# A change to a kernel

A Trainium2 kernel in Tile. Each change is traced through the code before it is run; then its result is given, and at the end why.

## The inputs

From the reference program:

~~~python
D_MODEL = 2048
BATCH = 1
SEQ = 256
DEPTH = 1
HEAD_DIM = 128
ATTN_GROUPS = ((128, 1), (512, 4), (2048, 16))
HEADS_PER_GROUP = 4
N_ATTN_HEADS = HEADS_PER_GROUP * len(ATTN_GROUPS)
ATTN_WIDTH = N_ATTN_HEADS * HEAD_DIM
ATTN_OUT_WIDTH = HEADS_PER_GROUP * HEAD_DIM
ROPE_THETA = 10000.0
POOL_WINDOWS = (2, 4, 8, 16)
POOL_GROUP_DIM = D_MODEL // 8
POOL_WIDTH = len(POOL_WINDOWS) * POOL_GROUP_DIM
N_MEM = 256
MEM_HEADS = 4
MEM_HEAD_DIM = D_MODEL // 8
MEM_WIDTH = MEM_HEADS * MEM_HEAD_DIM
N_BRANCHES = 3
IN_COLS = POOL_WIDTH + 3 * ATTN_WIDTH + MEM_WIDTH + N_BRANCHES * D_MODEL
D_FF = 5632
EPS = 1e-6
NEG = -1e30
kernel_name = "hybrid_gated_pool_dilated_mem_encoder"
_drawn_inputs = setup_inputs
def setup_inputs(seed: int = 0) -> dict:
    key = jax.random.key(seed)
    ks = iter(jax.random.split(key, 32))
    L = DEPTH
    def w(shape, fan_in):
        return jax.random.normal(next(ks), shape, jnp.float32) * fan_in ** -0.5
    def gain(shape):
        return 1.0 + 0.02 * jax.random.normal(next(ks), shape, jnp.float32)
    return {
        "x": jax.random.normal(next(ks), (BATCH, SEQ, D_MODEL), jnp.float32),
        "mem": jax.random.normal(next(ks), (BATCH, N_MEM, D_MODEL), jnp.float32),
        "positions": jnp.broadcast_to(jnp.arange(SEQ, dtype=jnp.int32), (BATCH, SEQ)),
        "ffn1_norm": gain((L, D_MODEL)),
        "ffn1_w_gate": w((L, D_MODEL, D_FF), D_MODEL),
        "ffn1_w_up": w((L, D_MODEL, D_FF), D_MODEL),
        "ffn1_w_down": w((L, D_FF, D_MODEL), D_FF),
        "mix_norm": gain((L, D_MODEL)),
        "w_in": w((L, D_MODEL, IN_COLS), D_MODEL),
        "b_gate": 0.01 * jax.random.normal(next(ks), (L, N_BRANCHES * D_MODEL), jnp.float32),
        "pool_w": w((L, len(POOL_WINDOWS), POOL_GROUP_DIM, POOL_GROUP_DIM), POOL_GROUP_DIM),
        "pool_scale": gain((L, POOL_WIDTH)),
        "mem_norm": gain((L, D_MODEL)),
        "w_mem_kv": w((L, D_MODEL, 2 * MEM_WIDTH), D_MODEL),
        "w_up_pool": w((L, POOL_WIDTH, D_MODEL), POOL_WIDTH),
        "w_up_attn": w((L, ATTN_OUT_WIDTH, D_MODEL), ATTN_OUT_WIDTH),
        "w_up_mem": w((L, MEM_WIDTH, D_MODEL), MEM_WIDTH),
        "w_out": w((L, D_MODEL, D_MODEL), D_MODEL),
        "ffn2_norm": gain((L, D_MODEL)),
        "ffn2_w_gate": w((L, D_MODEL, D_FF), D_MODEL),
        "ffn2_w_up": w((L, D_MODEL, D_FF), D_MODEL),
        "ffn2_w_down": w((L, D_FF, D_MODEL), D_FF),
        "final_norm": gain((D_MODEL,)),
    }
def setup_inputs(seed=0):
    import zlib
    import numpy as np
    out = dict(_drawn_inputs(seed))
    spreads = {}
    factors = {'ffn1_norm': 6.409,
     'mix_norm': 5.801,
     'b_gate': 35.837,
     'pool_scale': 20.088,
     'mem_norm': 35.058,
     'ffn2_norm': 25.261,
     'final_norm': 21.102}
    for name, (base, spread) in spreads.items():
        noise = np.random.default_rng([zlib.crc32(name.encode()), seed]).standard_normal(out[name].shape)
        drawn = base * np.exp(spread * noise) if base else spread * noise
        out[name] = __import__('jax').numpy.asarray(drawn.astype(out[name].dtype))
    for name, factor in factors.items():
        out[name] = (out[name] * factor).astype(out[name].dtype)
    return out
~~~

## The kernel

This version passes the check below. Parts that the changes do not touch are left out, as marked.

~~~python
from contextlib import ExitStack
import numpy as np
import concourse.bass as bass
import concourse.tile as tile
from concourse import mybir
from concourse._compat import with_exitstack
F32 = mybir.dt.float32
F32R = mybir.dt.float32r
BF16 = mybir.dt.bfloat16
I32 = mybir.dt.int32
AF = mybir.ActivationFunctionType
ALU = mybir.AluOpType
AX = mybir.AxisListType
P = 128
S = 256
T = S // P
D = 2048
KB = D // P
DFF = 5632
CW = 512
NCH = D // CW
EPS = 1e-6
NEG = -1e30
HEADS = 4
GROUPS = ((128, 1), (512, 4), (2048, 16))
WINDOWS = (2, 4, 8, 16)
POOLW = 1024
ATTNW = 1536
MEMW = 1024
C_Q = POOLW
C_K = C_Q + ATTNW
C_V = C_K + ATTNW
C_M = C_V + ATTNW
C_G = C_M + MEMW
ROUND = 1.5 * 2.0 ** 23
ROUND_FAR = 1.5 * 2.0 ** 33
WARM = 9
SPREAD = 32
SEVEN = (0, 2, 4, 6)
QUARTERS = {3: (0,), 4: (1,), 5: (2,), 6: (3,)}
STEPS = (0, 1, *sum((((c, c + 1), c + 2) for c in range(9)), ()), (9, 11))
def turn_parts():
    from fractions import Fraction
    pi = Fraction(
        314159265358979323846264338327950288419716939937510582097494459230781640628620899,
        10 ** 80,
    )
    rest = 1 / (2 * pi)
    parts = []
    for bits in (14, 26, 38, 50, 62):
        n = int(rest * 2 ** bits)
        parts.append(float(n) / 2.0 ** bits)
        rest -= Fraction(n, 2 ** bits)
    return parts
@with_exitstack
def tile_encoder_layer(ctx: ExitStack, tc: tile.TileContext, a: dict, out: bass.AP):
    nc = tc.nc
    sb = ctx.enter_context(tc.tile_pool(name="sb", bufs=1))
    ps = ctx.enter_context(tc.tile_pool(name="ps", bufs=1, space=bass.MemoryType.PSUM))
    count = [0]
    def nm(s):
        count[0] += 1
        return f"{s}{count[0]}"
    def slot(shape, dtype=F32, name="slot"):
        return sb.tile(shape, dtype, tag="slot", bufs=14, name=nm(name))
    def lslot():
        return slot([P, 2, 4, S], F32R, "lhs")
    def tmp(shape, name="tmp", dtype=F32):
        return sb.tile(shape, dtype, tag="tmp", bufs=4, name=nm(name))
    def half_tmp(shape, dtype, name):
        return sb.tile(shape, dtype, tag="half", bufs=2, name=nm(name))
    def small(shape, name="sm"):
        return sb.tile(shape, F32, tag="small", bufs=10, name=nm(name))
    def psum(i, shape, name="bank"):
        return ps.tile(shape, F32, tag=f"p{i}", bufs=1, name=nm(name))
    turn = {"acc": 0, "bank": 0}
    def acc_banks(sets=((0, 1), (2, 3))):
        turn["acc"] += 1
        return [psum(i, [P, CW], "acc") for i in sets[turn["acc"] % len(sets)]]
    def bank(shape, among=(4, 5, 6, 7)):
        turn["bank"] += 1
        return psum(among[turn["bank"] % len(among)], shape)
    def split(hi, lo, src, scale=None):
        if scale is None:
            nc.scalar.activation(hi, src, AF.Copy)
            nc.vector.tensor_sub(lo, src, hi.bitcast(F32))
        else:
            nc.scalar.activation(hi, src, AF.Copy, scale=scale)
            nc.vector.scalar_tensor_tensor(lo, src, scale, hi.bitcast(F32), op0=ALU.mult, op1=ALU.subtract)
    def operands():
        return [sb.tile([P, 2, CW], F32R, tag=tag, bufs=4, name=nm(tag)) for tag in ("wh", "wl")]
    def kept(wf, n):
        halves = [operands() for _ in range(2)]
        for i, (wh, wl) in enumerate(halves):
            m = min(2, n - 2 * i)
            split(wh[:, :m], wl[:, :m], wf[:, 2 * i : 2 * i + m])
        return halves
    def weights(w, row, col):
        wf = sb.tile([P, 4, CW], F32, tag="wf", bufs=3, name=nm("wf"))
        nc.sync.dma_start(out=wf, in_=w[col // CW, row // CW].rearrange("p (k c) -> p k c", k=4))
        return kept(wf, 4)
    def pair_weights(w, cols, j, seven, piece=2, beside=()):
        wf = sb.tile([P, 4, CW], F32, tag="wf", bufs=3, name=nm("wf"))
        beside = list(beside)
        halves = [operands() for _ in range(2)] if piece < 2 else None
        for n in range(2):
            block = w[n][cols[n] // CW, j // 2].rearrange("p (k c) -> p k c", k=4)
            for k in range(0, 2, piece):
                if beside:
                    beside.pop(0)()
                r = slice(2 * n + k, 2 * n + k + piece)
                nc.sync.dma_start(out=wf[:, r], in_=block[:, 2 * (j % 2) + k : 2 * (j % 2) + k + piece])
                if piece < 2:
                    wh, wl = halves[n]
                    split(wh[:, k : k + 1], wl[:, k : k + 1], wf[:, r])
        if not seven:
            return halves or kept(wf, 4)
        sums = slot([P, 4, CW], F32, "sums")
        nc.vector.tensor_add(sums[:, 0:2], wf[:, 1:3], wf[:, 3:4].to_broadcast([P, 2, CW]))
        nc.vector.tensor_add(sums[:, 2], sums[:, 0], wf[:, 2])
        nc.vector.tensor_add(sums[:, 3], sums[:, 2], wf[:, 0])
        th, tl = slot([P, 4, CW], F32R, "sumsh"), slot([P, 4, CW], F32R, "sumsl")
        for r in (slice(0, 2), slice(2, 4)):
            nc.scalar.activation(th[:, r], sums[:, r], AF.Copy)
            nc.vector.tensor_sub(tl[:, r], sums[:, r], th[:, r].bitcast(F32))
        return *kept(wf, 3), (th, tl)
    later = []
    pending = set()
    def queue(*work, soon=False):
        later.extend((f, soon) for f in work)
    def pop(ticks):
        due = max([k + 1 for k, (_, soon) in enumerate(later) if soon], default=0)
        n = max(-(-due // ticks), -(-len(later) // SPREAD))
        for _ in range(min(n, len(later))):
            later.pop(0)[0]()
    def flush():
        while later:
            later.pop(0)[0]()
    def gemm(lhs, w, row, col, last=False, sets=((0, 1), (2, 3))):
        parts = acc_banks(sets)
        n = 4 * len(lhs)
        order = []
        for kb in range(0, n, 4):
            order += [[(kb + k, t) for t in range(T)] for k in range(4)]
        if last:
            tail = sum(order[-6:], [])
            order = order[:-6] + [[x for x in tail if x[1] == t] for t in range(T)]
        W = {}
        for pairs in order:
            for kb, t in pairs:
                if kb // 4 not in W:
                    W[kb // 4] = weights(w, row + kb * P, col)
                L = lhs[kb // 4]
                if t == 0 and kb % 4 == 0 and id(L) in pending:
                    flush()
                if t == 0 and kb:
                    pop(n - kb)
                wh, wl = W[kb // 4][kb // 2 % 2]
                k = kb % 4
                hi = L[:, 0, k, t * P : (t + 1) * P]
                lo = L[:, 1, k, t * P : (t + 1) * P]
                nc.tensor.matmul(parts[t], lo, wh[:, k % 2], start=kb == 0, stop=False)
                nc.tensor.matmul(parts[t], hi, wh[:, k % 2], start=False, stop=False)
                nc.tensor.matmul(parts[t], hi, wl[:, k % 2], start=False, stop=kb == n - 1)
        return parts
    SEVEN_PRODUCTS = {
        "q1": (2, 1), "q7": (5, 5), "q5": (4, 4), "q6": (6, 6), "q2": (0, 0), "q4": (1, 7), "q3": (7, 2),
    }
    EIGHT_PRODUCTS = {"q2": (0, 0), "q4": (1, 0), "q3": (0, 1), "q8": (1, 1)}
    BANK = {"q1": 0, "q6": 1, "q7": 2, "q5": 3, "q2": 4, "q4": 5, "q3": 6, "q8": 7}
    def pair_gemm(lhs, w, cols, order, sevens, out, after_seven=(), before=None, pieces=None):
        pop(1)
        Q = {}
        def product(q, lhsh, lhsl, wh, wl, first, final):
            if q not in Q:
                Q[q] = psum(BANK[q], [P, CW], q)
            nc.tensor.matmul(Q[q], lhsl, wh, start=first, stop=False)
            nc.tensor.matmul(Q[q], lhsh, wh, start=False, stop=False)
            nc.tensor.matmul(Q[q], lhsh, wl, start=False, stop=final)
        def block(W, b):
            wh, wl = W[min(b // 2, 2)]
            i = b - 4 if b >= 4 else b % 2
            return wh[:, i], wl[:, i]
        def left_block(j, k, t):
            has, L = lhs[j]
            if has:
                return L[:, 0, 2 * k + t], L[:, 1, 2 * k + t]
            tile, half = L
            tok = slice(t * P, (t + 1) * P)
            return tile[:, 0, 2 * half + k, tok], tile[:, 1, 2 * half + k, tok]
        def steps(j, W):
            if j in sevens:
                L = lhs[j][1]
                for q, (i, b) in SEVEN_PRODUCTS.items():
                    yield q, (L[:, 0, i], L[:, 1, i]), block(W, b)
            else:
                for q, (t, n) in EIGHT_PRODUCTS.items():
                    for k in range(2):
                        yield q, left_block(j, k, t), block(W, 2 * n + k)
        total = {q: 0 for q in BANK}
        for j in order:
            if j in sevens:
                for q in SEVEN_PRODUCTS:
                    total[q] += 1
            else:
                for q in EIGHT_PRODUCTS:
                    total[q] += 2
        uses = {q: 0 for q in BANK}
        left = sum(7 if j in sevens else 8 for j in order)
        for j in order:
            if id(lhs[j]) in pending:
                flush()
            beside = before(j) if before is not None else ()
            W = pair_weights(w, cols, j, j in sevens, pieces(j) if pieces else 2, beside or ())
            for q, left_ops, right_ops in steps(j, W):
                uses[q] += 1
                product(q, *left_ops, *right_ops, uses[q] == 1, uses[q] == total[q])
                left -= 1
                if uses[q] == total[q]:
                    finish(q, Q, out)
                if left:
                    pop(left)
            if j == sevens[-1]:
                queue(*after_seven, soon=True)
    def finish(q, Q, out):
        (c11, c21), (c12, c22) = [[out[n][:, t] for t in range(T)] for n in range(2)]
        if q == "q1":
            nc.scalar.activation(c11, Q["q1"], AF.Copy)
        elif q == "q6":
            Q["v"] = half_tmp([P, CW], F32, "v")
            nc.vector.tensor_sub(Q["v"], Q["q6"], c11)
            nc.vector.tensor_sub(c21, Q["q7"], Q["v"])
            nc.vector.tensor_add(c12, Q["q5"], Q["v"])
            nc.vector.tensor_sub(c22, Q["q5"], c21)
        elif q not in ("q7", "q5"):
            c = {"q2": c11, "q4": c21, "q3": c12, "q8": c22}[q]
            nc.vector.tensor_add(c, Q[q], c)
    one = sb.tile([P, 1], F32, name="one")
    nc.vector.memset(one, 1.0)
    nc.scalar.activation(one, one, AF.Copy)
    idle_in = slot([P, CW], BF16, "idle")
    nc.vector.memset(idle_in, 0.0)
    idle_out = psum(7, [P, CW], "idle")
    for _ in range(WARM):
        nc.tensor.matmul(idle_out, idle_in[:, :P], idle_in, start=True, stop=True)
    gains = sb.tile([P, 4 * KB + 8], F32, name="gains")
    nc.sync.dma_start(out=gains, in_=a["gains"])
    g_ffn1, g_mix, g_mem, g_ffn2 = (gains[:, i * KB : (i + 1) * KB] for i in range(4))
    pool_scale = gains[:, 4 * KB :]
    ident = sb.tile([P, P], F32, name="ident")
    nc.gpsimd.memset(ident, 1.0)
    nc.gpsimd.affine_select(
        out=ident, in_=ident, pattern=[[-1, P]], base=0, channel_multiplier=1, compare_op=ALU.is_equal, fill=0.0
    )
    X = sb.tile([P, T, D], F32, name="X")
    def pair_tiles():
        kept, tiles = [], []
        for j in range(KB // 2):
            if j in SEVEN:
                tiles.append((True, slot([P, 2, 8, P], F32R, "seven")))
            else:
                if len(kept) % 2 == 0:
                    shared = lslot()
                kept.append(j)
                tiles.append((False, (shared, (len(kept) - 1) % 2)))
        return tiles
    def fill_pair(place, src, gain, early=False):
        seven, L = place
        if not seven:
            tile, half = L
            def part(k):
                j = 2 * half + k
                split(tile[:, 0, j], tile[:, 1, j], src()[:, k], gain[:, k : k + 1])
            return [lambda k=k: part(k) for k in range(2)]
        F = tmp([P, 8, P], "blocks")
        def own(k):
            nc.scalar.activation(
                F[:, 2 * k : 2 * k + 2], src()[:, k].rearrange("p (t c) -> p t c", t=T), AF.Copy, scale=gain[:, k : k + 1]
            )
        def sums():
            nc.vector.tensor_sub(F[:, 4], F[:, 3], F[:, 1])
            nc.vector.tensor_sub(F[:, 5], F[:, 2], F[:, 3])
            nc.vector.tensor_sub(F[:, 6], F[:, 2], F[:, 4])
            nc.vector.tensor_sub(F[:, 7], F[:, 0], F[:, 6])
        def parts(r):
            split(L[:, 0, r], L[:, 1, r], F[:, r])
        if early:
            def one(k):
                own(k)
                parts(slice(2 * k, 2 * k + 2))
            return [lambda: one(0), lambda: one(1), sums, lambda: parts(slice(4, 8))]
        return [lambda: own(0), lambda: own(1), sums, lambda: parts(slice(0, 8))]
    def turn_steps(src, half, among, then):
        state = {}
        def one(k, t):
            if not state:
                state["b"] = bank([P, 2, S], among)
            c = (2 * half + k) * P
            nc.tensor.transpose(state["b"][:, k, t * P : (t + 1) * P], src[:, t, c : c + P], ident)
        return [lambda k=k, t=t: one(k, t) for k in range(2) for t in range(T)] + then(lambda: state["b"])
    def turned_lhs(src, among, gain=None):
        L = lslot()
        pending.add(id(L))
        def then(half):
            def part(b, k=slice(0, 2)):
                r = slice(2 * half + k.start, 2 * half + k.stop)
                split(L[:, 0, r], L[:, 1, r], b()[:, k], None if gain is None else gain[:, r])
                if half and k.stop == 2:
                    pending.discard(id(L))
            if gain is None:
                return lambda b: [lambda: part(b)]
            return lambda b: [lambda k=k: part(b, slice(k, k + 1)) for k in range(2)]
        return L, [f for half in range(2) for f in turn_steps(src, half, among, then(half))]
    def turned_pairs(places, n, src, among, gain):
        pieces = []
        for half in range(2):
            place = places[2 * n + half]
            pending.add(id(place))
            g = gain[:, 2 * half : 2 * half + 2]
            pieces += turn_steps(src, half, among, lambda b, place=place, g=g: fill_pair(place, b, g))
            pieces.append(lambda place=place: pending.discard(id(place)))
        return pieces
    def turn_pieces(dst, src):
        to = dst.rearrange("p k (t i c) -> p t k i c", t=T, c=32)
        frm = src.rearrange("p t (k j c) -> p t k j c", j=4, c=32)
        def piece(i):
            for j in range(4):
                nc.vector.transpose(to[32 * j : 32 * j + 32, :, :, i], frm[32 * i : 32 * i + 32, :, :, j])
        return [lambda i=i: piece(i) for i in range(4)]
    def transposed(src, gain=None):
        L = lslot()
        pending.add(id(L))
        y = tmp([P, 4, S], "turned")
        def split_piece(half):
            r = slice(2 * half, 2 * half + 2)
            if gain is None:
                split(L[:, 0, r], L[:, 1, r], y[:, r])
            else:
                for j in range(2 * half, 2 * half + 2):
                    split(L[:, 0, j], L[:, 1, j], y[:, j], gain[:, j : j + 1])
            if half:
                pending.discard(id(L))
        queue(*turn_pieces(y, src))
        queue(*(lambda half=half: split_piece(half) for half in range(2)))
        return L
    def sumsq(ssq, t, n, src):
        junk = half_tmp([P, CW], BF16, "junk")
        nc.scalar.activation(junk, src, AF.Square, accum_out=ssq[:, t, n : n + 1])
    def rstd_tile(nt=T):
        return sb.tile([P, nt], F32, tag="rstd", bufs=4, name=nm("rstd"))
    def rstd_of(ssq, nt=T, r=None):
        if r is None:
            r = rstd_tile(nt)
        v, q = small([P, nt]), small([P, nt])
        nc.vector.reduce_sum(v, ssq, axis=AX.X)
        nc.vector.tensor_scalar(v, v, 1.0 / D, EPS, op0=ALU.mult, op1=ALU.add)
        nc.scalar.activation(q, v, AF.Sqrt)
        nc.vector.reciprocal(r, q)
        nc.vector.tensor_mul(q, r, r)
        nc.vector.tensor_mul(q, q, v)
        nc.vector.tensor_scalar(q, q, -0.5, 1.5, op0=ALU.mult, op1=ALU.add)
        nc.vector.tensor_mul(r, r, q)
        return r
    def late_rstd(ssq):
        r = rstd_tile()
        queue(lambda: rstd_of(ssq, r=r))
        return r
    def ssq_tile():
        return sb.tile([P, T, NCH], F32, tag="ssq", bufs=2, name=nm("ssq"))
    lhs1 = pair_tiles()
    ssq1 = ssq_tile()
    rstd1 = []
    xts = []
    def load_x(j):
        if j % 4 == 0:
            xts.append(slot([P, 8, S], F32, "xt"))
        xt = xts[-1][:, 2 * (j % 4) : 2 * (j % 4) + 2]
        step = 1 if j == 0 else 2
        fill = fill_pair(lhs1[j], lambda: xt, g_ffn1[:, 2 * j : 2 * j + 2], early=j == 0)
        def part(k):
            nc.sync.dma_start(out=xt[:, k : k + step], in_=a["xT"][:, 2 * j + k : 2 * j + k + step, :])
            for f in fill[:1] if step == 1 else fill:
                f()
            del fill[:1]
            if step == 1 and k == 1:
                queue(*fill)
        def rows(q):
            t, half = q // 2, slice((q % 2) * D // 2, (q % 2 + 1) * D // 2)
            nc.sync.dma_start(out=X[:, t, half], in_=a["x"][t * P : (t + 1) * P, half])
            def squares():
                for n in (2 * (q % 2), 2 * (q % 2) + 1):
                    sumsq(ssq1, t, n, X[:, t, n * CW : (n + 1) * CW])
            queue(squares)
        pieces = [lambda k=k: part(k) for k in range(0, 2, step)]
        return pieces + [lambda q=q: rows(q) for q in QUARTERS.get(j, ())]
    def ffn(lhs, rstd, w_gate, w_up, w_down, after_chunk, operand=None, first=None, side={}):
        hT = {}
        turns = []
        def up(c, after_down, before_down):
            nonlocal turns
            opening = c == 0 and first is not None
            kw = dict(before=first, pieces=lambda j: 1 if j == 0 else 2) if opening else {}
            g, u = tmp([P, T, CW], "gate"), tmp([P, T, CW], "up")
            sevens = SEVEN[-1:] if c == 0 else SEVEN[2::2] if c == 1 else SEVEN
            order = (1, 0, 3, 2, 5, 4, 6, 7) if after_down else range(KB // 2)
            pair_gemm(lhs, (w_gate, w_up), (c * CW, c * CW), order, sevens, (g, u), turns, **kw)
            if opening:
                queue(lambda: rstd.append(rstd_of(ssq1)), soon=True)
            def silu(t):
                nc.scalar.activation(g[:, t], g[:, t], AF.Silu, scale=rstd[0][:, t : t + 1])
            def product(t):
                nc.vector.scalar_tensor_tensor(
                    u[:, t], u[:, t], rstd[0][:, t : t + 1], g[:, t], op0=ALU.mult, op1=ALU.mult
                )
            queue(*(lambda t=t, f=f: f(t) for t in range(T) for f in (silu, product)), soon=True)
            hT[c], turns = turned_lhs(u, (4, 5) if before_down else (0, 1))
            if before_down:
                queue(*turns)
                turns = []
        def down(chunks, pieces, final):
            operands = [hT.pop(c) for c in range(*chunks)]
            for n in range(NCH):
                if pieces:
                    queue(*pieces[n], soon=True)
                acc = gemm(operands, w_down, chunks[0] * CW, n * CW, last=final and n == NCH - 1 and first is None)
                def residual(t, n=n, acc=acc):
                    xs = X[:, t, n * CW : (n + 1) * CW]
                    nc.vector.scalar_tensor_tensor(xs, acc[t], 0.5, xs, op0=ALU.mult, op1=ALU.add)
                    if final:
                        after_chunk(n, t)
                queue(*(lambda t=t, f=residual: f(t) for t in range(T)), soon=True)
                if final and operand is not None:
                    operand(n)
        for i, step in enumerate(STEPS):
            if isinstance(step, int):
                up(step, i > 0 and not isinstance(STEPS[i - 1], int), not isinstance(STEPS[i + 1], int))
            else:
                down(step, side.get(i, ()), i == len(STEPS) - 1)
    rope = sb.tile([P, T, 2, P], F32, name="rope")
    H = 64
    def rope_pieces():
        freq = tmp([P, H], "freq")
        pos_i = sb.tile([P, T], I32, name="pos_i")
        pos = small([P, T], "pos")
        work = slot([P, 14, T * H], F32, "angle")
        hi_r = slot([P, T * H], F32R, "hi_r")
        whole = slot([P, 10, T * H], F32, "whole")
        ang, hi, lo, acc = work[:, 10], work[:, 11], work[:, 12], work[:, 13]
        prod = work[:, :10]
        def load():
            nc.sync.dma_start(out=freq, in_=a["freq"])
            nc.sync.dma_start(out=pos_i, in_=a["positions"])
        def angles():
            nc.vector.tensor_copy(pos, pos_i)
            for t in range(T):
                nc.vector.tensor_scalar(ang[:, t * H : (t + 1) * H], freq, pos[:, t : t + 1], None, op0=ALU.mult)
            nc.vector.tensor_copy(hi_r, ang)
            nc.vector.tensor_copy(hi, hi_r.bitcast(F32))
            nc.vector.tensor_sub(lo, ang, hi)
            for i, part in enumerate(turn_parts()):
                nc.vector.tensor_scalar(work[:, i], lo, part, None, op0=ALU.mult)
                nc.vector.tensor_scalar(work[:, 5 + i], hi, part, None, op0=ALU.mult)
        def within(m):
            nc.vector.tensor_scalar(whole, prod, m, -m, op0=ALU.add, op1=ALU.add)
            nc.vector.tensor_sub(prod, prod, whole)
        def wrap(x):
            nc.vector.tensor_scalar(whole[:, 0], x, ROUND, -ROUND, op0=ALU.add, op1=ALU.add)
            nc.vector.tensor_sub(x, x, whole[:, 0])
        def total():
            nc.vector.tensor_add(acc, work[:, 4], work[:, 9])
            wrap(acc)
            for i in (3, 8, 2, 7, 1, 6, 0, 5):
                nc.vector.tensor_add(acc, acc, work[:, i])
                wrap(acc)
        def tables():
            quarter = ang
            nc.vector.tensor_scalar_add(quarter, acc, 0.25)
            wrap(quarter)
            scale = float(np.float32(2 * np.pi))
            for t in range(T):
                c, s = quarter[:, t * H : (t + 1) * H], acc[:, t * H : (t + 1) * H]
                nc.scalar.activation(rope[:, t, 0, :H], c, AF.Sin, scale=scale)
                nc.scalar.activation(rope[:, t, 0, H:], c, AF.Sin, scale=scale)
                nc.scalar.activation(rope[:, t, 1, :H], s, AF.Sin, scale=-scale)
                nc.scalar.activation(rope[:, t, 1, H:], s, AF.Sin, scale=scale)
        return [load, angles, lambda: within(ROUND_FAR), lambda: within(ROUND), total, tables]
    mem_lhs_in = []
    mem_rstd = []
    def mem_pieces():
        ssq = ssq_tile()
        rows, columns = {}, {}
        def load(t=None, n=None):
            if t is not None:
                rows[t] = slot([P, D], F32, "mem")
                nc.sync.dma_start(out=rows[t], in_=a["mem"][t * P : (t + 1) * P, :])
            else:
                columns[n] = tmp([P, 4, S], "xt")
                nc.sync.dma_start(out=columns[n], in_=a["memT"][:, 4 * n : 4 * n + 4, :])
        def squares(t, n):
            sumsq(ssq, t, n, rows[t][:, n * CW : (n + 1) * CW])
            if (t, n) == (T - 1, NCH - 1):
                mem_rstd.append(rstd_of(ssq))
        def operand(n, k):
            if k == 0:
                mem_lhs_in.append(lslot())
            L, j = mem_lhs_in[n], 4 * n + k
            split(L[:, 0, k], L[:, 1, k], columns[n][:, k], g_mem[:, j : j + 1])
        def operands(n):
            return [lambda k=k: operand(n, k) for k in range(4)]
        def all_squares(t):
            return [lambda n=n: squares(t, n) for n in range(NCH)]
        return [
            [lambda: load(n=0), lambda: load(t=0)],
            [lambda: load(n=1), lambda: load(t=1), *operands(0), *all_squares(0)],
            [lambda: load(n=2), lambda: load(n=3), *operands(1), *all_squares(1)],
            [*operands(2), *operands(3)],
        ]
    def side_work():
        return {len(STEPS) - 1: mem_pieces()}
    lhs_mix = []
    ssq2 = ssq_tile()
    def after1(n, t):
        src = X[:, :, n * CW : (n + 1) * CW]
        sumsq(ssq2, t, n, src[:, t])
    def operand1(n):
        src = X[:, :, n * CW : (n + 1) * CW]
        L, pieces = turned_lhs(src, (4, 5, 6, 7), g_mix[:, 4 * n : 4 * n + 4])
        lhs_mix.append(L)
        queue(*[lambda: None] * 2, *pieces, soon=True)
    ffn(
        lhs1, rstd1, a["ffn1_w_gate"], a["ffn1_w_up"], a["ffn1_w_down"], after1,
        operand1, first=load_x, side=side_work(),
    )
    rstd2 = late_rstd(ssq2)
    def scaled_copy(dst, acc, r):
        def copy(t):
            nc.scalar.activation(dst[:, t], acc[t], AF.Copy, scale=r[:, t : t + 1])
        queue(*(lambda t=t: copy(t) for t in range(T)), soon=True)
    def scaled_split(dst, acc, r):
        def part(t):
            split(dst[:, 0, t], dst[:, 1, t], acc[t], r[:, t : t + 1])
        queue(*(lambda t=t: part(t) for t in range(T)), soon=True)
    w_in = a["w_in"]
    mem_lhs = [lslot() for _ in range(2)]
    THREE = ((1, 0), (0, 0), (0, 1))
    def mem_head(qT, kT, v, h, L):
        state = {}
        def scores():
            b = bank([P, T, S])
            for t in range(T):
                for db in range(2):
                    j = 2 * h + db
                    for x, y in THREE:
                        nc.tensor.matmul(
                            b[:, t], qT[:, x, j, t * P : (t + 1) * P], kT[:, y, j],
                            start=db == 0 and x == 1, stop=db == 1 and y == 1,
                        )
            mx, den = small([P, T]), small([P, T])
            scale = 256 ** -0.5
            nc.vector.reduce_max(mx, b, axis=AX.X)
            nc.vector.tensor_scalar(mx, mx, -scale, None, op0=ALU.mult)
            p = half_tmp([P, T, S], F32, "pm")
            for t in range(T):
                nc.scalar.activation(
                    p[:, t], b[:, t], AF.Exp, bias=mx[:, t : t + 1], scale=scale, accum_out=den[:, t : t + 1]
                )
            nc.vector.reciprocal(den, den)
# ... lines 568 to 570 left out
        def turn(mb, t):
            if mb == t == 0:
                state["y"] = bank([P, 2, S])
            nc.tensor.transpose(
                state["y"][:, mb, t * P : (t + 1) * P], state["p"][:, t, mb * P : (mb + 1) * P], ident
            )
        def parts():
            pT = state["pT"] = tmp([P, 2, 2, S], "pTs", F32R)
            split(pT[:, 0], pT[:, 1], state["y"])
        def values(db):
            if db == 0:
                state["b"] = bank([P, 2, S])
            c = h * 2 * P + db * P
            for mb in range(2):
                for x, z in THREE:
                    nc.tensor.matmul(
                        state["b"][:, db], v[:, x, mb, c : c + P], state["pT"][:, z, mb],
                        start=mb == 0 and x == 1, stop=mb == 1 and z == 1,
                    )
        def result(L):
            j = 2 * h
            split(L[:, 0, j : j + 2], L[:, 1, j : j + 2], state["b"])
        turns = [lambda mb=mb, t=t: turn(mb, t) for t in range(T) for mb in range(2)]
        return [scores], [*turns, parts], [lambda: values(0), lambda: values(1), lambda L=L: result(L)]
    for n in range(2):
        acc = gemm(mem_lhs_in, a["w_mem_kv"], 0, n * CW)
# ... lines 597 to 599 left out
        acc = gemm(mem_lhs_in, a["w_mem_kv"], 0, MEMW + n * CW)
        v = slot([P, 2, T, CW], F32R, "vm")
        scaled_split(v, acc, mem_rstd[0])
        acc = gemm(lhs_mix, w_in, 0, C_M + n * CW)
# ... lines 604 to 610 left out
        queue(lambda n=n: pending.discard(id(mem_lhs[n])))
# ... lines 612 to 614 left out
    def convert_band(g):
        nc.scalar.activation(band[:, g : g + 2], band_f[:, g : g + 2], AF.Copy)
    queue(*(lambda g=g: convert_band(g) for g in (0, 2)))
    pool_lhs = [lslot(), lslot()]
    def pooling(n, u):
# ... lines 620 to 642 left out
        L = pool_lhs[n]
# ... lines 644 to 660 left out
        acc = gemm(lhs_mix, w_in, 0, n * CW)
        u = slot([P, 2, T, CW], F32R, "u")
        scaled_split(u, acc, rstd2)
        queue(lambda n=n, u=u: pooling(n, u))
        queue(lambda n=n: pending.discard(id(pool_lhs[n])))
    merged = [slot([P, T, 2 * CW], F32, "merged") for _ in range(2)]
    def merged_chunk(n):
        return merged[n // 2][:, :, (n % 2) * CW : (n % 2 + 1) * CW]
    def gated(i, n, lhs, w_up, first, beside=None):
        bg = half_tmp([P, CW], F32, "bg")
        nc.sync.dma_start(
            out=bg, in_=a["b_gate"][:, i * D + n * CW : i * D + (n + 1) * CW].partition_broadcast(P)
        )
        acc = gemm(lhs_mix, w_in, 0, C_G + i * D + n * CW)
        g = tmp([P, T, CW], "gate")
        def gate(t, acc=acc):
            nc.vector.scalar_tensor_tensor(
                g[:, t], acc[t], rstd2[:, t : t + 1], bg, op0=ALU.mult, op1=ALU.add
            )
            nc.scalar.activation(g[:, t], g[:, t], AF.Sigmoid)
# ... lines 681 to 685 left out
        def merge(t):
            if first:
                nc.vector.tensor_mul(m[:, t], y[t], g[:, t])
            else:
                nc.vector.tensor_mul(g[:, t], y[t], g[:, t])
                nc.vector.tensor_add(m[:, t], m[:, t], g[:, t])
# ... lines 692 to 697 left out
    def scale_rope():
        for t in range(T):
            nc.vector.tensor_scalar(rope[:, t], rope[:, t], rstd2[:, t : t + 1], None, op0=ALU.mult)
# ... lines 701 to 727 left out
        acc = gemm(lhs_mix, w_in, 0, C_V + g * CW)
# ... lines 729 to 743 left out
        scale = 128 ** -0.5
# ... lines 745 to 754 left out
    def turned_scores(state):
        def one(k, t):
            if k == t == 0:
                state["pT"] = tmp([P, 4, S], "pT")
            if k % 2 == t == 0:
                state["b"] = bank([P, 2, S])
            nc.tensor.transpose(
                state["b"][:, k % 2, t * P : (t + 1) * P], state["p"][:, t, k * P : (k + 1) * P], ident
            )
        def copy(k):
            nc.scalar.activation(state["pT"][:, k : k + 2], state["b"], AF.Copy)
        return [
            f for k in (0, 2)
            for f in [lambda i=i, t=t: one(i, t) for i in (k, k + 1) for t in range(T)] + [lambda k=k: copy(k)]
        ]
    def mix_values(h, pT):
        b = bank([P, S])
        cols = slice(h * P, (h + 1) * P)
        for mb in range(T):
            nc.tensor.matmul(b, values[0][:, mb, cols], pT[:, mb], start=mb == 0, stop=False)
        for g in (1, 2):
            for t in range(T):
                blk = slice(t * P, (t + 1) * P)
                nc.tensor.matmul(
                    b[:, blk], values[g][:, t, cols], pT[:, 1 + g, blk], start=False, stop=g == 2 and t == T - 1
                )
        split(attn_lhs[0][:, 0, h], attn_lhs[0][:, 1, h], b)
    for n in range(NCH):
        state = {}
        queue(lambda h=n, state=state: scores(h, state))
        queue(*[lambda: None] * 5, *turned_scores(state))
        gated(2, n, mem_lhs, a["w_up_mem"], False, lambda h=n, state=state: mix_values(h, state["pT"]))
    pending.add(id(attn_lhs[0]))
    queue(lambda: pending.discard(id(attn_lhs[0])))
    merged_lhs = []
    for n in range(NCH):
        gated(1, n, attn_lhs, a["w_up_attn"], False)
        merged_lhs.append(transposed(merged_chunk(n)))
    lhs3 = pair_tiles()
    ssq3 = ssq_tile()
    for n in range(NCH):
        acc = gemm(merged_lhs, a["w_out"], 0, n * CW)
        xs = X[:, :, n * CW : (n + 1) * CW]
        def residual(t, n=n, acc=acc, xs=xs):
            nc.vector.tensor_add(xs[:, t], acc[t], xs[:, t])
            sumsq(ssq3, t, n, xs[:, t])
        queue(*(lambda t=t, f=residual: f(t) for t in range(T)), soon=True)
        queue(*turned_pairs(lhs3, n, xs, (4, 5, 6, 7) if n < NCH - 1 else (0, 1), g_ffn2[:, 4 * n : 4 * n + 4]), soon=n < NCH - 1)
    rstd3 = late_rstd(ssq3)
    ssq4 = ssq_tile()
    gains4 = []
    XG = []
    def after2(n, t):
        c = slice(n * CW, (n + 1) * CW)
        if n == 0 and t == 0:
            gains4.append(slot([P, D], F32, "gf"))
            XG.extend(slot([P, D], F32, "xg") for _ in range(T))
            nc.sync.dma_start(out=gains4[0], in_=a["final_norm"].partition_broadcast(P))
        gf = gains4[0]
        sumsq(ssq4, t, n, X[:, t, c])
        nc.vector.tensor_mul(XG[t][:, c], X[:, t, c], gf[:, c])
        if n == 2 and t == T - 1:
            nc.scalar.activation(one, ssq4[:, 0, :1], AF.Sqrt)
        if n == NCH - 1:
            r = rstd_of(ssq4[:, t : t + 1], 1)
            rows = slice(t * P, (t + 1) * P)
            for c0, c1, c2 in ((0, 640, 1024), (1024, 1664, 2048)):
                nc.vector.tensor_scalar(XG[t][:, c0:c1], XG[t][:, c0:c1], r, None, op0=ALU.mult)
                nc.scalar.activation(XG[t][:, c1:c2], XG[t][:, c1:c2], AF.Copy, scale=r)
                (nc.scalar if c0 else nc.sync).dma_start(out=out[rows, c0:c2], in_=XG[t][:, c0:c2])
    ffn(lhs3, [rstd3], a["ffn2_w_gate"], a["ffn2_w_up"], a["ffn2_w_down"], after2)
    flush()
_MATRICES = [
# ... lines 828 to 830 left out
def _token_order():
    r = np.arange(16).reshape(4, 4).T.reshape(-1)
    return (r[:, None] + 16 * np.arange(S // 16)).reshape(-1)
def _constants():
# ... lines 835 to 841 left out
    for w in WINDOWS:
        lo, hi = np.clip(i - w // 2, 0, S), np.clip(i + w // 2 + 1, 0, S)
        inside = (i[:, None] >= lo) & (i[:, None] < hi)
        bands.append(inside - (hi - lo) * np.eye(S))
        counts.append(hi - lo)
    band = np.stack(bands).astype(np.float32).reshape(4, T, P, S).transpose(2, 0, 1, 3)
    inv = np.float32(1) / np.stack(counts).astype(np.float32)
# ... lines 849 to 855 left out
def kernel(**inputs):
# ... lines 857 to 859 left out
    order = _token_order()
    x = i["x"][0][order]
    def columns(v):
        return v.reshape(-1, P).T
    def blocks(v):
        return v.reshape(S, KB, P).transpose(2, 1, 0)
    def tiles(w):
        k, n = w.shape
        w = w.reshape(k // CW, 4, P, n // CW, CW).transpose(3, 0, 2, 1, 4)
        return w.reshape(n // CW, k // CW, P, 4 * CW)
# ... lines 870 to 887 left out
    args = {
        k[3:]: nc.dram_tensor(k, v.shape, mybir.dt.from_np(v.dtype), kind="ExternalInput").ap()
        for k, v in arrays.items()
    }
    out = nc.dram_tensor("out", (S, D), F32, kind="ExternalOutput").ap()
# ... lines 893 to 899 left out
~~~

## The check

Each version is built for the chip and then run in the instruction-level simulator with its race detector on. The run must end, and the outputs must be finite and agree with the reference within bounds. A version can fail by a data race, a semaphore race, a deadlock, NaN or inf, wrong values, a read of memory that it has not written, or a refusal by the build. The simulator fills memory that was never written with NaN and refuses most reads of bytes that still belong to an earlier tile. Tile gives a tile its slot at its first write; tiles of one tag take their slots in the order in which the code first writes them, while other ready work may be reordered; a deadlock over slots is found when the kernel is built.

## Change 1, to the kernel above

~~~diff
--- before.py
+++ after.py
@@ -36,9 +36,10 @@
 ROUND_FAR = 1.5 * 2.0 ** 33
 WARM = 9
 SPREAD = 32
-SEVEN = (0, 2, 4, 6)
+SEVEN = (1, 3, 4, 6, 7)
 QUARTERS = {3: (0,), 4: (1,), 5: (2,), 6: (3,)}
-STEPS = (0, 1, *sum((((c, c + 1), c + 2) for c in range(9)), ()), (9, 11))
+HID = DFF // CW
+BETWEEN = 4
 def turn_parts():
     from fractions import Fraction
     pi = Fraction(
@@ -57,6 +58,7 @@
     nc = tc.nc
     sb = ctx.enter_context(tc.tile_pool(name="sb", bufs=1))
     ps = ctx.enter_context(tc.tile_pool(name="ps", bufs=1, space=bass.MemoryType.PSUM))
+    dr = ctx.enter_context(tc.tile_pool(name="dr", bufs=1, space=bass.MemoryType.DRAM))
     count = [0]
     def nm(s):
         count[0] += 1
@@ -88,7 +90,7 @@
             nc.scalar.activation(hi, src, AF.Copy, scale=scale)
             nc.vector.scalar_tensor_tensor(lo, src, scale, hi.bitcast(F32), op0=ALU.mult, op1=ALU.subtract)
     def operands():
-        return [sb.tile([P, 2, CW], F32R, tag=tag, bufs=4, name=nm(tag)) for tag in ("wh", "wl")]
+        return [sb.tile([P, 2, CW], F32R, tag=tag, bufs=6, name=nm(tag)) for tag in ("wh", "wl")]
     def kept(wf, n):
         halves = [operands() for _ in range(2)]
         for i, (wh, wl) in enumerate(halves):
@@ -168,7 +170,7 @@
     }
     EIGHT_PRODUCTS = {"q2": (0, 0), "q4": (1, 0), "q3": (0, 1), "q8": (1, 1)}
     BANK = {"q1": 0, "q6": 1, "q7": 2, "q5": 3, "q2": 4, "q4": 5, "q3": 6, "q8": 7}
-    def pair_gemm(lhs, w, cols, order, sevens, out, after_seven=(), before=None, pieces=None):
+    def pair_gemm(lhs, w, cols, order, sevens, out, after_seven=(), before=None, pieces=None, between=()):
         pop(1)
         Q = {}
         def product(q, lhsh, lhsl, wh, wl, first, final):
@@ -207,6 +209,9 @@
                     total[q] += 2
         uses = {q: 0 for q in BANK}
         left = sum(7 if j in sevens else 8 for j in order)
+        done = 0
+        between = list(between)
+        places = [BETWEEN + (7 * len(sevens) - 1 - BETWEEN) * i // max(1, len(between) - 1) for i in range(len(between))]
         for j in order:
             if id(lhs[j]) in pending:
                 flush()
@@ -218,11 +223,17 @@
                 left -= 1
                 if uses[q] == total[q]:
                     finish(q, Q, out)
+                done += 1
+                while places and done >= places[0]:
+                    places.pop(0)
+                    between.pop(0)()
                 if left:
                     pop(left)
             if j == sevens[-1]:
                 queue(*after_seven, soon=True)
     def finish(q, Q, out):
+        if not out:
+            out.extend(tmp([P, T, CW], name) for name in ("gate", "up"))
         (c11, c21), (c12, c22) = [[out[n][:, t] for t in range(T)] for n in range(2)]
         if q == "q1":
             nc.scalar.activation(c11, Q["q1"], AF.Copy)
@@ -252,7 +263,7 @@
     nc.gpsimd.affine_select(
         out=ident, in_=ident, pattern=[[-1, P]], base=0, channel_multiplier=1, compare_op=ALU.is_equal, fill=0.0
     )
-    X = sb.tile([P, T, D], F32, name="X")
+    XD = [[dr.tile([P, CW], F32, name=f"x{n}{t}") for t in range(T)] for n in range(NCH)]
     def pair_tiles():
         kept, tiles = [], []
         for j in range(KB // 2):
@@ -371,6 +382,7 @@
     ssq1 = ssq_tile()
     rstd1 = []
     xts = []
+    rows_of = []
     def load_x(j):
         if j % 4 == 0:
             xts.append(slot([P, 8, S], F32, "xt"))
@@ -386,24 +398,36 @@
                 queue(*fill)
         def rows(q):
             t, half = q // 2, slice((q % 2) * D // 2, (q % 2 + 1) * D // 2)
-            nc.sync.dma_start(out=X[:, t, half], in_=a["x"][t * P : (t + 1) * P, half])
+            if q % 2 == 0:
+                rows_of.append(slot([P, D], F32, "x"))
+            X = rows_of[t]
+            nc.sync.dma_start(out=X[:, half], in_=a["x"][t * P : (t + 1) * P, half])
             def squares():
                 for n in (2 * (q % 2), 2 * (q % 2) + 1):
-                    sumsq(ssq1, t, n, X[:, t, n * CW : (n + 1) * CW])
+                    sumsq(ssq1, t, n, X[:, n * CW : (n + 1) * CW])
+                    nc.gpsimd.dma_start(out=XD[n][t], in_=X[:, n * CW : (n + 1) * CW])
             queue(squares)
         pieces = [lambda k=k: part(k) for k in range(0, 2, step)]
         return pieces + [lambda q=q: rows(q) for q in QUARTERS.get(j, ())]
-    def ffn(lhs, rstd, w_gate, w_up, w_down, after_chunk, operand=None, first=None, side={}):
+    def x_chunk(n):
+        xs = tmp([P, T, CW], "xs")
+        for t in range(T):
+            nc.sync.dma_start(out=xs[:, t], in_=XD[n][t])
+        return xs
+    def ffn(lhs, rstd, w_gate, w_up, w_down, after_chunk, operand=None, first=None, side=()):
         hT = {}
         turns = []
-        def up(c, after_down, before_down):
+        def up(c):
             nonlocal turns
             opening = c == 0 and first is not None
             kw = dict(before=first, pieces=lambda j: 1 if j == 0 else 2) if opening else {}
-            g, u = tmp([P, T, CW], "gate"), tmp([P, T, CW], "up")
-            sevens = SEVEN[-1:] if c == 0 else SEVEN[2::2] if c == 1 else SEVEN
-            order = (1, 0, 3, 2, 5, 4, 6, 7) if after_down else range(KB // 2)
-            pair_gemm(lhs, (w_gate, w_up), (c * CW, c * CW), order, sevens, (g, u), turns, **kw)
+            out = []
+            sevens = SEVEN[-1:] if c == 0 else SEVEN[2:] if c == 1 else SEVEN
+            order = [j for j in range(KB // 2) if j not in sevens]
+            order = order + list(sevens) if c == 0 else list(sevens) + order
+            between = down_pieces(c - 2) if c > 1 else ()
+            pair_gemm(lhs, (w_gate, w_up), (c * CW, c * CW), order, sevens, out, turns, between=between, **kw)
+            g, u = out
             if opening:
                 queue(lambda: rstd.append(rstd_of(ssq1)), soon=True)
             def silu(t):
@@ -413,29 +437,41 @@
                     u[:, t], u[:, t], rstd[0][:, t : t + 1], g[:, t], op0=ALU.mult, op1=ALU.mult
                 )
             queue(*(lambda t=t, f=f: f(t) for t in range(T) for f in (silu, product)), soon=True)
-            hT[c], turns = turned_lhs(u, (4, 5) if before_down else (0, 1))
-            if before_down:
+            hT[c], turns = turned_lhs(u, (0, 1) if c < HID - 1 else (4, 5))
+            if c == HID - 1:
                 queue(*turns)
-                turns = []
-        def down(chunks, pieces, final):
-            operands = [hT.pop(c) for c in range(*chunks)]
-            for n in range(NCH):
-                if pieces:
-                    queue(*pieces[n], soon=True)
-                acc = gemm(operands, w_down, chunks[0] * CW, n * CW, last=final and n == NCH - 1 and first is None)
-                def residual(t, n=n, acc=acc):
-                    xs = X[:, t, n * CW : (n + 1) * CW]
-                    nc.vector.scalar_tensor_tensor(xs, acc[t], 0.5, xs, op0=ALU.mult, op1=ALU.add)
-                    if final:
-                        after_chunk(n, t)
-                queue(*(lambda t=t, f=residual: f(t) for t in range(T)), soon=True)
-                if final and operand is not None:
-                    operand(n)
-        for i, step in enumerate(STEPS):
-            if isinstance(step, int):
-                up(step, i > 0 and not isinstance(STEPS[i - 1], int), not isinstance(STEPS[i + 1], int))
-            else:
-                down(step, side.get(i, ()), i == len(STEPS) - 1)
+        def down_pieces(c):
+            L = hT.pop(c)
+            W = {}
+            def piece(n, t):
+                if t == 0:
+                    W[n] = weights(w_down, c * CW, n * CW)
+                b = psum(7, [P, CW], "down")
+                for k in range(4):
+                    wh, wl = W[n][k // 2]
+                    hi = L[:, 0, k, t * P : (t + 1) * P]
+                    lo = L[:, 1, k, t * P : (t + 1) * P]
+                    nc.tensor.matmul(b, lo, wh[:, k % 2], start=k == 0, stop=False)
+                    nc.tensor.matmul(b, hi, wh[:, k % 2], start=False, stop=False)
+                    nc.tensor.matmul(b, hi, wl[:, k % 2], start=False, stop=k == 3)
+                y = half_tmp([P, CW], F32, "y")
+                nc.scalar.activation(y, b, AF.Copy, scale=0.5)
+                nc.gpsimd.dma_start(out=XD[n][t], in_=y, accum_op=ALU.add)
+            return [lambda n=n, t=t: piece(n, t) for n in range(NCH) for t in range(T)]
+        for c in range(HID):
+            up(c)
+        operands = [hT.pop(c) for c in (HID - 2, HID - 1)]
+        for n in range(NCH):
+            if side:
+                queue(*side[n], soon=True)
+            xs = x_chunk(n)
+            acc = gemm(operands, w_down, (HID - 2) * CW, n * CW, last=n == NCH - 1 and first is None)
+            def residual(t, n=n, acc=acc, xs=xs):
+                nc.vector.scalar_tensor_tensor(xs[:, t], acc[t], 0.5, xs[:, t], op0=ALU.mult, op1=ALU.add)
+                after_chunk(n, t, xs)
+            queue(*(lambda t=t, f=residual: f(t) for t in range(T)), soon=True)
+            if operand is not None:
+                operand(n, xs)
     rope = sb.tile([P, T, 2, P], F32, name="rope")
     H = 64
     def rope_pieces():
@@ -515,21 +551,18 @@
             [lambda: load(n=2), lambda: load(n=3), *operands(1), *all_squares(1)],
             [*operands(2), *operands(3)],
         ]
-    def side_work():
-        return {len(STEPS) - 1: mem_pieces()}
     lhs_mix = []
     ssq2 = ssq_tile()
-    def after1(n, t):
-        src = X[:, :, n * CW : (n + 1) * CW]
-        sumsq(ssq2, t, n, src[:, t])
-    def operand1(n):
-        src = X[:, :, n * CW : (n + 1) * CW]
+    def after1(n, t, xs):
+        nc.gpsimd.dma_start(out=XD[n][t], in_=xs[:, t])
+        sumsq(ssq2, t, n, xs[:, t])
+    def operand1(n, src):
         L, pieces = turned_lhs(src, (4, 5, 6, 7), g_mix[:, 4 * n : 4 * n + 4])
         lhs_mix.append(L)
         queue(*[lambda: None] * 2, *pieces, soon=True)
     ffn(
         lhs1, rstd1, a["ffn1_w_gate"], a["ffn1_w_up"], a["ffn1_w_down"], after1,
-        operand1, first=load_x, side=side_work(),
+        operand1, first=load_x, side=mem_pieces(),
     )
     rstd2 = late_rstd(ssq2)
     def scaled_copy(dst, acc, r):
@@ -793,10 +826,11 @@
     lhs3 = pair_tiles()
     ssq3 = ssq_tile()
     for n in range(NCH):
+        xs = x_chunk(n)
         acc = gemm(merged_lhs, a["w_out"], 0, n * CW)
-        xs = X[:, :, n * CW : (n + 1) * CW]
         def residual(t, n=n, acc=acc, xs=xs):
             nc.vector.tensor_add(xs[:, t], acc[t], xs[:, t])
+            nc.gpsimd.dma_start(out=XD[n][t], in_=xs[:, t])
             sumsq(ssq3, t, n, xs[:, t])
         queue(*(lambda t=t, f=residual: f(t) for t in range(T)), soon=True)
         queue(*turned_pairs(lhs3, n, xs, (4, 5, 6, 7) if n < NCH - 1 else (0, 1), g_ffn2[:, 4 * n : 4 * n + 4]), soon=n < NCH - 1)
@@ -804,15 +838,15 @@
     ssq4 = ssq_tile()
     gains4 = []
     XG = []
-    def after2(n, t):
+    def after2(n, t, xs):
         c = slice(n * CW, (n + 1) * CW)
         if n == 0 and t == 0:
             gains4.append(slot([P, D], F32, "gf"))
             XG.extend(slot([P, D], F32, "xg") for _ in range(T))
             nc.sync.dma_start(out=gains4[0], in_=a["final_norm"].partition_broadcast(P))
         gf = gains4[0]
-        sumsq(ssq4, t, n, X[:, t, c])
-        nc.vector.tensor_mul(XG[t][:, c], X[:, t, c], gf[:, c])
+        sumsq(ssq4, t, n, xs[:, t])
+        nc.vector.tensor_mul(XG[t][:, c], xs[:, t], gf[:, c])
         if n == 2 and t == T - 1:
             nc.scalar.activation(one, ssq4[:, 0, :1], AF.Sqrt)
         if n == NCH - 1:
~~~

### Trace

1. The diff, hunk by hunk.
- Constants: `SEVEN` goes from (0, 2, 4, 6) to (1, 3, 4, 6, 7); `STEPS` goes; `HID` = 11, `BETWEEN` = 4.
- A DRAM pool `dr`; `X` in SBUF becomes `XD[n][t]`, eight DRAM tiles [128, 512].
- `operands()`: tags wh and wl go from bufs 4 to 6.
- `pair_gemm`: a `between` list, run at `places`, counted by `done`.
- `finish`: `out` may be empty and is then filled with two `tmp` tiles.
- `load_x`: x rows go to "slot" tiles, then by gpsimd DMA to `XD`.
- `ffn`: `x_chunk` loads; a new product order; `down_pieces` on PSUM tag p7 with an accumulating DMA; a last two-chunk gemm.
- `mem_pieces` is passed directly; `after1`, `operand1`, the w_out residual and `after2` take `xs`.

2. Space. `X` took 2 * 2048 * 4 = 16384 B per partition. A wh or wl tile is 2 * 512 * 4 = 4096 B; two more of each is 16384 B. The two cancel. `xs` is 4096 B in "tmp", whose "blocks" tile is already 8 * 128 * 4 = 4096 B. `y` is 2048 B in "half", where `v` is 2048 B. The SBUF total does not move.

3. `pair_tiles` with the new `SEVEN`: five seven tiles, and j = 0, 2, 5 share two `lslot`s, so 7 slots of 8192 B instead of 6. In a middle trip the live slots are 7 + hT of c-2, c-1 and c (3) + sums, sumsh, sumsl (3) = 13 of 14. This fits.

4. `load_x(0)`: j = 0 is no longer a seven, so `fill_pair` returns two parts. `part(0)` loads `xt[:, 0:1]` and runs fill 0, which reads `src()[:, 0]`; `part(1)` does the same for column 1. `queue(*fill)` then queues nothing. The `early` branch is not reached. Each column is loaded before its split, so this closes.

5. `rows`: q = 0 appends `rows_of[0]`, q = 1 uses it (t = 0), q = 2 appends the second, q = 3 uses it. j = 3 to 6 have one load part and one rows piece, and `pair_weights` with piece = 2 pops two. All four quarters run. The queued `squares` store all eight `XD` tiles, and they are queued in `later` before the soon `rstd_of(ssq1)`, so they are emitted before it. The first accumulate is emitted in c = 2, later.

6. `down_pieces` in c = 2: 5 sevens, 35 seven products. `places` = 4 + 30*i//7 = 4, 8, 12, 16, 21, 25, 30, 34. q8 also lies on bank 7; does it clash with "down"? `SEVEN_PRODUCTS` has no q8, and the order is `list(sevens) + order`, so q8 first appears at product 36. All eight pieces are emitted by product 34. Each piece is one start..stop group, read by ACT before the next holder of tag p7. No clash.

7. Is `hT[c-2]` complete when `down_pieces` reads it, with no `pending` test there? Its turns are queued soon after the last seven of up(c-1), with 24 eight products still to come (25 in the emission of left: c = 1 has 40). `pop(left)` at left = 1 empties every soon item. The turns are emitted before up(c) starts. Their banks (0, 1) were q1 and q6, both final at the last seven. Closed.

8. The accumulating DMA: `nc.gpsimd.dma_start(out=XD[n][t], in_=y, accum_op=ALU.add)`. The Trainium skill's DMA page ties accumulate to SWDGE (GpSimd), which this is; both sides are F32, so no cast. The page warns that an accumulate next to another access of the same bytes loses data unless the semaphore is waited on. `XD[n][t]` is a framework-tracked tile, so store, accumulates and the `x_chunk` load are dependent accesses of one tile. No fault shows.

9. wh/wl slots: the running pair holds 2 of each tag, W[n] of the down piece 2, the next pair 2: 6 of 6. This fits.

10. Now `finish` and its order. The lines:
`c11, c21 ... = out[n][:, t]`
q1: `nc.scalar.activation(c11, Q["q1"], AF.Copy)`
q6: writes c21, c12, c22 = `nc.vector.tensor_sub(c22, Q["q5"], c21)`
others: `nc.vector.tensor_add(c, Q[q], c)`, which reads c.
So q2, q4, q3 and q8 must finish after q1 and q6. Does each order satisfy that?

11. Chunks c ≥ 1: sevens come first. q1 and q6 become final in the last seven (products 29 and 32 for c ≥ 2); q2, q4, q3 and q8 become final in j = 5. `finish` order is q1, q7, q5, q6, then the four adds. Correct.

12. Chunk c = 0: `sevens = SEVEN[-1:]` = (7,), and `order = order + list(sevens)` = 0, 1, 2, 3, 4, 5, 6, 7. Totals: q8 gets 2 per eight step, 7 steps, so 14, and nothing from the seven. q1 gets 1, at j = 7. `uses["q8"]` reaches 14 at the last product of j = 6, product 56 of 63. Then `if uses[q] == total[q]: finish(q, Q, out)` runs `finish("q8")` before any product of j = 7. Before the change the seven was j = 6 and j = 7 was an eight, so q8 became final last.

13. What does that call do? `out` is empty, so it makes "gate" and "up". c22 is `out[1][:, 1]`, the second half of "up". `nc.vector.tensor_add(c22, Q["q8"], c22)` is the first instruction on that tile: it reads c22 with no earlier write under that name. The tile gets its slot at this very instruction. By then the seven fills of j = 1, 3, 4 and 6 have each written a "blocks" tile, four tiles in the four "tmp" slots, all 4096 B. "up" therefore lands on bytes that carry an earlier "blocks" tile; had a slot been fresh, the bytes would be unwritten. Either way the read is of bytes the tile never wrote.

14. Does anything rescue it? No: no memset precedes it. Later, in j = 7, the q6 finish overwrites c22 with `q5 - c21`, and q8 has already been finished, so its sum of 14 products is lost. Even with the bad read ignored, block c22 of chunk 0 would be wrong by the whole q8 term, a finite error.

15. The rest, briefly. The last gemm uses chunks 9 and 10 at row 9 * 512, and c = 2..10 covered 0..8, so all 11 are covered. "tmp" around `side[2]`: columns 1, 2, 3 and xs2 are four of four, with xs1's turns queued ahead of those loads. `after1` stores xs back to `XD`, and the w_out loop reloads it. ffn2 meets the same c = 0 order, now with `first` None: the same fault again, since `order` depends on c == 0 alone.

16. Weighing. The certain and earliest fault is `finish("q8")` in chunk 0 of the first ffn: a data dependence fixed by the code order, on every schedule. The read comes first, the lost q8 term (wrong values) second. NaN would show only if the read of unwritten bytes were allowed through. The forecast is a refused read of bytes that the tile never wrote.

Verdict before the run: it reads memory that it has not written, or goes out of bounds (chance of passing: 3 in 100).

### Result

The version read memory that it had not written, or went out of bounds.

~~~text
RuntimeError: Attempt to read data for sbuf tensor up69_446 (id: 73) accessed memory that's potentially conflicting with
  - blocks23_154 (line 71, id: 27)
~~~

## Trying a fix

Steps 12 and 13 found it: up69_446 (id 73) is the tile whose `c22` half the early q8 addition reads, and blocks23_154 (id 27, line 71) is an earlier holder of that "tmp" slot. Chunk 0 needs an eight-product pair after its seven; both ffn calls share that line.

~~~diff
--- before.py
+++ after.py
@@ -425,5 +425,5 @@
             sevens = SEVEN[-1:] if c == 0 else SEVEN[2:] if c == 1 else SEVEN
             order = [j for j in range(KB // 2) if j not in sevens]
-            order = order + list(sevens) if c == 0 else list(sevens) + order
+            order = order[:-1] + list(sevens) + order[-1:] if c == 0 else list(sevens) + order
             between = down_pieces(c - 2) if c > 1 else ()
             pair_gemm(lhs, (w_gate, w_up), (c * CW, c * CW), order, sevens, out, turns, between=between, **kw)
~~~

Chunk 0 runs 0 to 5, then 7, then 6. q1 and q6 finish in pair 7 and write all four blocks; the four additions finish in pair 6. Loading 7 before 6 uses the same `xt`, and both quarters of the second row tile still load in order. In ffn2 the `pop(left)` calls emit the turns of 6 and 7 before q1 takes bank 0. Counts stay within 4 "tmp" and 14 "slot". A hidden fault in the DRAM accumulation remains the main risk. Chance of passing: 77 in 100.

The patched version passed the check.

The pass confirms that an order with pair 7 before pair 6 in chunk 0 cures the refused read, and the values agree with the reference; the patched version was not run on a chip. It does not show that every queue timing was exercised. One line changed and nothing of the change is given up, though chunk 0's seven no longer stands last. Another place to mend is `finish`, which could hold q8's addition until q6 has written c22.

## Why change 1 failed

The rule is in `finish`: q1 and q6 store into the blocks of `out`, the finishes of q2, q4, q3 and q8 add to them, and those of q7 and q5 do nothing, so q8 must finish after q6. Before the change chunk 0 ran `range(KB // 2)` with `SEVEN` ending in 6, so the eight j = 7 came last. A chip would lose the whole q8 sum from c22 (not run).

The trace in hindsight. Step 12 decided it, and step 13 foretold the pair of tiles in the message. False steps:
- Step 3: "hT of c-2, c-1 and c (3)" counts one too many. In a middle trip `hT[c]` is only made at the end of `up(c)`, and its turns, passed as `after_seven`, first write it in `up(c + 1)`. The count is 7 + 2 + 3 = 12 of 14, which still fits.
- Step 6: "4, 8, 12, 16, 21, 25, 30, 34" should read 4, 8, 12, 16, 21, 25, 29, 34, since 4 + 180 // 7 = 29. "q8 first appears at product 36" should be 42, as q2, q4 and q3 take 36 to 41. All pieces still precede q8.
- Step 7: "25 in the emission of left" is wrong; `left` is 24 after the last seven for c ≥ 2.

Step 8 rests on assumed tracking of DRAM tiles. The patched version keeps those accumulates, and its pass covers only the simulator. The second fault, the lost q8 term of step 14, is cured by the same reordering.

To carry over. When a change reorders the steps of a product whose results are partly stored and partly added into the same output, compute for every chunk, the special first one included, when each sum becomes final, and check that the storing finishes precede the adding ones.
